# A change to a kernel

A Trainium2 kernel in raw Bass. Each change is traced through the code before it is run; then its result is given, and at the end why.

## The inputs

From the reference program:

~~~python
D_MODEL = 1024
BATCH = 1
SEQ = 256
DEPTH = 1
HEAD_DIM = 64
RWKV_HEADS = 8
RWKV_WIDTH = RWKV_HEADS * HEAD_DIM
MOBA_HEADS = 8
MOBA_WIDTH = MOBA_HEADS * HEAD_DIM
DECAY_LORA = 64
AAA_LORA = 64
GATE_LORA = 160
MOBA_BLOCK = 256
MOBA_TOPK = 3
Q_CHUNK = 64
ROT_DIM = HEAD_DIM // 4
ROPE_THETA = 500000.0
D_FF = 2816
CONV_WIDTH = 3
NORM_EPS = 1e-6
GN_EPS = 64e-5
N_BRANCH = 2
RWKV_IN = 3 * RWKV_WIDTH + DECAY_LORA + AAA_LORA + GATE_LORA
MOBA_IN = 3 * MOBA_WIDTH
GATE_IN = N_BRANCH * D_MODEL
IN_COLS = RWKV_IN + MOBA_IN + GATE_IN
DEPTH_2 = 2
CHUNK = 64
Q_BLOCK = 128
N_MIXERS = 2
N_HEADS = 16
D_ATT = N_HEADS * HEAD_DIM
SSM_GROUP = 16
D_SSM = D_MODEL
N_GROUPS = D_SSM // SSM_GROUP
STATE = 64
_FF_RAW = -(-8 * D_MODEL // 3)
D_FF_2 = -(-_FF_RAW // 256) * 256
N_FOX = (DEPTH_2 + 1) // 2
N_S5 = DEPTH_2 // 2
EPS = 1e-6
DT_MIN = 1e-3
DT_MAX = 1e-1
_drawn_inputs = setup_inputs
def setup_inputs(seed=0):
    out = dict(first_inputs(seed))
    for name, value in second_inputs(seed + 1).items():
        if name != "x":
            out[name + "_2"] = value
    return out
def setup_inputs(seed=0):
    import zlib
    import numpy as np
    out = dict(_drawn_inputs(seed))
    spreads = {}
    factors = {'w_decay_up': 5.408,
     'rwkv_ln_g': 5.681,
     'rwkv_ln_b': 4.033,
     'q_norm_g': 8.0,
     'k_norm_g': 8.0,
     'ffn_conv_b': 3.472,
     'fox_q_gain_2': 4.602,
     'fox_k_gain_2': 4.59,
     's5_lam_re_2': 8.0,
     's5_c_re_2': 2.684,
     's5_c_im_2': 2.681,
     'mix_post_gain_2': 2.981,
     'ffn_pre_gain_2': 2.71,
     'ffn_post_gain_2': 3.9}
    for name, (base, spread) in spreads.items():
        noise = np.random.default_rng([zlib.crc32(name.encode()), seed]).standard_normal(out[name].shape)
        drawn = base * np.exp(spread * noise) if base else spread * noise
        out[name] = jnp.asarray(drawn.astype(out[name].dtype))
    for name, factor in factors.items():
        out[name] = (out[name] * factor).astype(out[name].dtype)
    return out
~~~

## The kernel

This version passes the check below. Parts that the changes do not touch are left out, as marked.

~~~python
from contextlib import ExitStack
import numpy as np
import concourse.bass as bass
from concourse import mybir
ALU = mybir.AluOpType
ACT = mybir.ActivationFunctionType
F32 = mybir.dt.float32
F32R = mybir.dt.float32r
BF16 = mybir.dt.bfloat16
I32 = mybir.dt.int32
AX = mybir.AxisListType.X
P = 128
S = 256
D = 1024
# ... lines 15 to 17 left out
TAIL = 4
# ... lines 19 to 22 left out
def stream_plan():
# ... lines 24 to 31 left out
    plan += [("dn0", 22, 512), ("dn1", 22, 512)]
# ... lines 33 to 35 left out
    for l in range(2):
# ... lines 37 to 43 left out
        plan += [(f"{l}dn0", 22, 512), (f"{l}dn1", 22, 512)]
# ... lines 45 to 68 left out
    def done(self, sem, *event, by=1):
        n = self.counts[id(sem)] = self.counts.get(id(sem), 0) + by
        assert self.values.get(event, (sem, n)) == (sem, n), event
        self.values[event] = (sem, n)
        return sem
    def also(self, event, same_as):
        self.values[event] = self.values[same_as]
    def at(self, *event):
        return self.values[event]
# ... lines 78 to 81 left out
        self.done, self.also = marks.done, marks.also
    def at(self, *event):
        return None, 0
# ... lines 85 to 89 left out
    def wait_ge(self, sem, value):
        if self.seen.get(id(sem), 0) < value:
            self.eng.wait_ge(sem, value)
            self.seen[id(sem)] = value
# ... lines 94 to 100 left out
        self.name, self.free, self.held = name, (), False
# ... lines 102 to 104 left out
def slab_list():
    slabs = []
    for name, nk, w in stream_plan():
        if name == "sg0":
            slabs += [(f"sg{c}", kp, w) for h_ in range(2) for c in range(2) for kp in (2 * h_, 2 * h_ + 1)]
        elif name != "sg1":
            slabs += [(name, kp, w) for kp in range(nk // 2)]
    return slabs
SLABS = slab_list()
def order_of_work():
    order = []
    def emit(*piece):
        order.append(piece)
    wps = [Bank(("w", i)) for i in range(4)]
    tps = [Bank(("t", i)) for i in range(4)]
    at = {"load": 0, "split": 0, "use": 0, "piece": 0}
# ... lines 121 to 132 left out
    def load_next():
        if at["load"] < len(SLABS):
            emit("load", at["load"])
            at["load"] += 1
    def split_next():
        if at["split"] < len(SLABS):
# ... lines 139 to 145 left out
    def stream(name, nk, acts, after=None, banks=None):
        if banks is None:
# ... lines 148 to 150 left out
        def use(n, kp, j, sub, done):
            assert SLABS[n][0:2] == (name, kp), (SLABS[n], name, kp)
            k = 2 * kp + sub
            first, last = k == 0, k == nk - 1
            emit("product", name, n, k, j, banks[j].name, acts.name, acts.k0, first, last, done,
                 both_sides(acts.tok[k])[j], banks[j].free if first else ())
        def beside():
            for g in list(background):
                if next(g, g) is g:
                    background.remove(g)
        nkp = nk // 2
        whole_kp = nkp if after is None else nkp - TAIL
        for kp in range(whole_kp):
            n = at["use"]
            while at["split"] <= min(n + LOOK, len(SLABS) - 1):
# ... lines 166 to 177 left out
        if after is not None:
            assert not pending
            n0 = at["use"]
            while at["split"] < n0 + TAIL:
                split_next()
            for j in range(2):
                for m in range(TAIL):
# ... lines 185 to 196 left out
    def whole(gen):
        while True:
            try:
                next(gen)
            except StopIteration as e:
                return e.value
    def settle():
        while background:
            whole(background.pop(0))
# ... lines 206 to 220 left out
    def to_acts(src, ready, acts, nk, gain=None, k0=0, extra=(), kbs=None):
        for kb in kbs or range(nk // 2):
            b, p, k = bank(), new(), k0 + 2 * kb
            emit("to_acts", p, src, kb, acts.name, acts.k0 + k, gain and (gain[0], gain[1] + k), b.name, b.free,
                 [kb_of(ready[j], kb) for j in range(2)], extra)
            acts.tok[k] = acts.tok[k + 1] = ("lo_of", p, 1)
            if gain is not None:
                acts.tok[k] = ("lo_of", p, 0)
# ... lines 229 to 248 left out
        return tuple(e for part in ready for e in part) if isinstance(ready, list) else (ready,)
# ... lines 250 to 260 left out
    def take(dst, name, j, c0, w, func, b, extra=()):
        assert norm["tok"] is not None
        emit("take", dst, name, j, c0, w, func, b.name, norm["tok"], extra)
        b.free = (("take", name, j),)
    emit("eps")
# ... lines 266 to 298 left out
    def attention(kind, nh, qk_t, v_t, step, toks=None):
        ob = None
        toks = [] if toks is None else toks
# ... lines 302 to 327 left out
    for i, name in enumerate(("mq", "mk")):
        banks = whole(stream(name, 8, main))
# ... lines 330 to 341 left out
    banks = whole(stream("mv", 8, main))
# ... lines 343 to 352 left out
        done = ()
# ... lines 354 to 381 left out
        b.free = (("key_sqrt",),)
# ... lines 383 to 402 left out
    def rwkv_inputs():
        jobs = []
        def work():
            while jobs and next(jobs[0], jobs) is jobs:
                jobs.pop(0)
        last_z = []
        for name, dst, w, m0, then in (("wl", "lor", 288, 12, decay_prep), ("wk", "zk", 512, 4, key_prep),
                                       ("wr", "zr", 512, 0, None), ("wv", "zv", 512, 8, bonus_prep)):
            g = stream(name, 8, main)
# ... lines 412 to 415 left out
            banks = whole(g)
# ... lines 417 to 422 left out
            if then is not None:
# ... lines 424 to 434 left out
    def gate_groups():
        for g in range(4):
            banks = yield from stream(f"g{g}", 8, main)
# ... lines 438 to 452 left out
        b.free = (("key_tokens", name),)
# ... lines 454 to 488 left out
        b.free = (("U", c),)
# ... lines 490 to 503 left out
    def branch_b():
        for c in range(2):
            bb = yield from stream(f"bb{c}", 4, ybA)
# ... lines 507 to 513 left out
        b.free = (("y_centre", kb),)
# ... lines 515 to 519 left out
    b.free = (("y_sqrt",),)
# ... lines 521 to 524 left out
        b.free = (("y_scaled", kb),)
# ... lines 526 to 529 left out
    for c in range(2):
        ba = whole(stream(f"ba{c}", 4, ya))
# ... lines 532 to 535 left out
    def residual(stage, names, nk, acts, first, between=None):
# ... lines 537 to 539 left out
        banks = whole(stream(names[0], nk, acts))
        for j in range(2):
            add(0, j, banks)
        if between is not None:
            pending.append(between)
        whole(stream(names[1], nk, acts, {(0, TAIL - 1): lambda b_: add(1, 0, b_), (1, 1): lambda b_: first(),
                                          (1, TAIL - 1): lambda b_: add(1, 1, b_)}))
    x1 = [[(("x", f"wo{c}", j),) for c in range(2)] for j in range(2)]
    first, second = turnover(x1, "norm2_g", 0)
    residual("wo", ["wo0", "wo1"], 8, main, first)
# ... lines 550 to 555 left out
            held[u] = (bank(), bank())
            for part, b, dst, name, c0 in ((0, held[u][0], a_dst, a_name, ca), (1, held[u][1], b_dst, b_name, cb)):
                b.held = True
                emit("conv_T", i, u, part, dst, name, c0, b.name, b.free)
            if u == n - 1:
                at_free[0] = at_free[1] = (("conv_T", i, u, 0), ("conv_T", i, u, 1))
        def copy_a(u):
            b = held[u][0]
            emit("conv_a", i, u, b.name, aT_free[u])
            b.free, b.held = (("conv_a", i, u),), False
        def convolve(u):
            emit("convolve", i, u, cv_free[u])
            aT_free[u] = (("convolve", i, u),)
        def gate(u):
            b = held[u][1]
            emit("conv_gate", i, u, b.name)
            b.free, b.held = (("conv_gate", i, u),), False
        def low(u):
            emit("conv_lo", i, u)
            cv_free[u] = (("conv_lo", i, u),)
            k = 4 * i + 2 * u
            ffn.tok[k] = ffn.tok[k + 1] = ("conv_lo", i, u)
        stages = [across, copy_a, convolve, lambda u: emit("conv_gelu", i, u), gate, lambda u: emit("conv_hi", i, u), low]
        for step in range(len(stages) + n - 1):
            for u in range(n):
                if 0 <= step - u < len(stages):
                    stages[step - u](u)
            yield
    def take_group(dst, name, banks, extra):
        for j in range(2):
            take(dst, name, j, 0, 512, "Copy", banks[j], extra)
    for i in range(5):
        banks = whole(stream(f"ua{i}", 8, main, {(0, 0): lambda b_, f=second: f()} if i == 0 else None))
        take_group("at0", f"ua{i}", banks, at_free[0])
        banks = whole(stream(f"ub{i}", 8, main))
        settle()
        take_group("at1", f"ub{i}", banks, at_free[1])
        background.append(conv_tiles(i, 2, "at0", f"ua{i}", 0, "at1", f"ub{i}", 0))
    banks = whole(stream("ut", 8, main))
    take_group("at0", "ut", banks, at_free[0])
    settle()
    background.append(conv_tiles(5, 1, "at0", "ut", 0, "at0", "ut", 256))
    x2 = [[(("x", f"dn{c}", j),) for c in range(2)] for j in range(2)]
    x2_all = tuple(e for j in range(2) for c in range(2) for e in x2[j][c])
    first, second = turnover(x2, "mix_pre", 0, early=(0, 1))
    residual("dn", ["dn0", "dn1"], 22, ffn, first, lambda: to_acts("x", x2, main, 8, gain=("mix_pre", 0), kbs=[0, 1]))
    gains = [0]
    gain_free = [()]
    def postnorm(names, nk, acts, then=None, begun=None):
        i = gains[0]
# ... lines 606 to 622 stand in the diff
                emit("post_add", i, c, j)
        def half_way(banks):
            take_in(1, 0, banks)
            close(0)
# ... lines 627 to 635 stand in the diff
        return done, second
    def swiglu(l, second, then=None):
        ffn = Acts(f"f{l + 1}")
        sg_free = [(), ()]
        def groups(i, ready):
            to_acts(f"sg{i % 2}", ready, ffn, 4, k0=4 * i)
            sg_free[i % 2] = (ffn.tok[4 * i + 3],)
        for i in range(5):
            name, dst = f"{l}ug{i}", f"sg{i % 2}"
            banks = whole(stream(name, 8, main, {(0, 2): lambda b_: second()} if i == 0 else None))
            for j in range(2):
                take(dst, name, j, 0, 512, "Silu", banks[j], sg_free[i % 2])
            up = f"{l}uu{i}"
            banks = whole(stream(up, 8, main))
            for j in range(2):
                emit("gate_up", dst, name, up, j, 0, 512, banks[j].name)
                banks[j].free = (("gate_up", up, j),)
            pending.append(lambda i=i, up=up: groups(i, [("gate_up", up, j) for j in range(2)]))
        name = f"{l}ut"
        banks = whole(stream(name, 8, main))
        for j in range(2):
            take("sg1", name, j, 0, 256, "Silu", banks[j], sg_free[1])
            emit("gate_up", "sg1", name, name, j, 256, 256, banks[j].name)
            banks[j].free = (("gate_up", name, j),)
        to_acts("sg1", [("gate_up", name, j) for j in range(2)], ffn, 2, k0=20)
        return postnorm([f"{l}dn0", f"{l}dn1"], 22, ffn, then)
    emit("fox_start", x2_all)
    told = {}
    def forget_gates():
        for _ in range(4):
            yield
        emit("forget_split")
        yield
        b = bank()
        b.held = True
        emit("forget_mm", b.name, b.free, tuple(e for k in range(8) for e in both_sides(main.tok[k])))
        while norm["tok"] is None:
            yield
        emit("forget_row", b.name, norm["tok"])
        yield
        emit("forget_take", b.name)
        b.free, b.held = (("forget_take",),), False
        yield
        emit("forget", 0, None)
        yield
        emit("forget", 1, None)
        yield
        emit("forget", 2, None)
        yield
        emit("forget", 3, None)
# ... lines 686 to 693 left out
    for i, name in enumerate(("fq", "fk")):
        for c in range(2):
            banks = whole(stream(f"{name}{c}", 8, main, {(0, 0): lambda b_, f=second: f()} if name == "fq" and c == 0 else None))
# ... lines 697 to 700 left out
    b.free = (("forget_q",),)
# ... lines 702 to 718 left out
    for c in range(2):
        banks = whole(stream(f"fv{c}", 8, main))
# ... lines 721 to 723 left out
    def fox_gates():
        for c in range(2):
            banks = yield from stream(f"fg{c}", 8, main)
# ... lines 727 to 730 left out
    way_out = stream("fo0", 8, main)
# ... lines 732 to 751 left out
    fillers.append(fox_out())
    half = [0]
    def step4():
        half[0] += 1
        if half[0] % 3 == 0 or half[0] > 30:
            fill()
    fox_ready = tuple(qk_t) + (("forget_q",), ("forget_part", 2), ("chead",))
    attention("f", 16, fox_ready, tuple(("take", f"fv{c}", j) for c in range(2) for j in range(2)), step4, q_o)
    gated_heads(3)
    finish()
    next(way_out)
    to_acts("fq", gated_ready(3), main, 8, kbs=[3])
    x3, second = postnorm(["fo0", "fo1"], 8, main, ("ffn_pre", 0), way_out)
    x3_all = tuple(e for j in range(2) for c in range(2) for e in x3[j][c])
    emit("s5_loads", x3_all)
    def s5_tables():
        for i in range(5):
            emit("s5_columns", i, x3_all)
            yield
        emit("c_compact")
        yield
        for k in range(3):
            for i in range(3):
                emit("c_power", k, i)
                yield
        for i in range(4):
            b = bank()
            emit("a_rows", i, b.name, b.free)
            b.free = (("a_rows", i),)
            yield
        emit("s5_skip")
        for k in (2, 1, 0):
            for i in range(6):
                emit("b_power", k, i)
                yield
                if at["use"] < down_slab:
                    yield
        for g in range(4):
            for i in range(6):
                emit("s5_angle", g, i)
                if i % 2:
                    yield
        while at["use"] < sine_slab:
            yield
        for g in range(4):
            emit("s5_sines", g)
            yield
        while at["use"] < dead_slab:
            yield
        emit("c_zero")
        for k in range(3):
# ... lines 803 to 809 stand in the diff
    k_bank = [None]
    def local_weights():
        for p in range(5):
            if p < 4:
                b = bank()
                emit("b_turn", p, b.name, b.free)
                b.free = (("b_turned", p),)
            if p:
                if p % 2:
                    k_bank[0] = bank()
                    k_bank[0].held = True
                emit("k_build", p - 1, k_bank[0].name, k_bank[0].free)
                if p % 2 == 0:
                    emit("k_table", p // 2 - 1, k_bank[0].name)
                    k_bank[0].free = (("k_table", p // 2 - 1),)
                    k_bank[0].held = False
            yield
    us_ready = [[(("take", f"si{c}", j),) for c in range(2)] for j in range(2)]
    u_t = [[], []]
    si_banks = wps[2 * wpair[0]:2 * wpair[0] + 2]
    background.append(local_weights())
    banks = whole(stream("si0", 8, main, {(0, 2): lambda b_, f=second: f()}))
    for j in range(2):
        take("h", "si0", j, 0, 512, "Copy", banks[j])
    soon.append(lambda: u_t[0].extend(heads_T("h", "uT", 8, us_ready, kbs=[0, 1])))
    bu = {}
    def drive(m_):
        bs = [bank() for _ in range(4)]
        emit("drive", m_, [b.name for b in bs], [b.free for b in bs], tuple(u_t[m_]))
        for q in range(4):
            bu[4 * m_ + q] = bs[q]
            bs[q].held = True
    def turn(n):
        b = bu.pop(n)
        emit("s5_turn", n, b.name)
        b.free, b.held = (("turn_im", n),), False
    y_banks = [None, None]
    def near(m_, banks):
        y_banks[m_] = banks
        emit("s5_near", m_, [b.name for b in banks], [b.free for b in banks])
    def parts(kb):
        b = y_banks[kb // 2][kb % 2]
        emit("s5_parts", kb, b.name)
        b.free = (("s5_gelu", kb),)
        main.tok[2 * kb] = main.tok[2 * kb + 1] = ("s5_lo", kb)
    def split_to(n):
        while at["split"] < min(at["use"] + TAIL, n):
            split_next()
    g = stream("si1", 8, main)
    next(g)
    next(g)
# ... lines 861 to 873 left out
    banks = whole(g)
# ... lines 875 to 907 left out
    sg = [stream("sg0", 8, main, banks=si_banks)]
# ... lines 909 to 915 left out
    sg.append(stream("sg1", 8, main, banks=b2))
# ... lines 917 to 930 left out
        b.free = (("glu_y", kb),)
        main.tok[2 * kb] = main.tok[2 * kb + 1] = ("glu_lo", kb)
    sigmoids(0, whole(sg[0]))
# ... lines 934 to 936 left out
    sigmoids(1, whole(sg[1]))
# ... lines 938 to 946 left out
def place(nc, ctx):
# ... lines 948 to 954 left out
    t.x = sb("x", [P, 2, D])
    t.h = sb("h", [P, 2, D])
# ... lines 957 to 960 left out
    t.eps = sb("eps", [P, 4])
    t.st = sb("st", [P, 64])
    t.nt = sb("nt", [P, 4, 64])
    t.bank = {}
# ... lines 965 to 967 left out
    t.acts = {"a": (a_hi, a_lo)}
    with ExitStack() as s1:
# ... lines 970 to 987 left out
        t.mss = t.st[:, 8:40].rearrange("p (i j h) -> p i j h", i=2, j=2)
# ... lines 989 to 1019 left out
    def hidden(name, stack):
        t.acts[name] = (sb(name + "_hi", [P, 22, S], F32R, stack), sb(name + "_lo", [P, 22, S], F32R, stack))
    with ExitStack() as s3:
        hidden("f0", s3)
        t.at = [sb(f"at{i}", [P, 2, 512], F32, s3) for i in range(2)]
        t.aT = [sb(f"aT{i}", [P, 2, S], F32, s3) for i in range(2)]
        t.cv = [sb(f"cv{i}", [P, 2, S], F32, s3) for i in range(2)]
    t.gain = sb("gain0", [P, D])
    t.sqj = sb("sqj", [P, 512])
    with ExitStack() as s4:
        t.fq, t.fk, t.fv, t.fgt = (sb(name, [P, 2, D], F32, s4) for name in ("fq", "fk", "fv", "fgt"))
# ... lines 1031 to 1092 left out
def s5_unit(t, n):
# ... lines 1094 to 1096 left out
    tt = slice(16 * m_ + q, 16 * m_ + q + 13, 4)
    cosines, sines = (x[:, tt, :].unsqueeze(2).to_broadcast([P, 4, 2, 64]) for x in (t.ct, t.stb))
    return a, b, flat, cosines, sines, tt
def sync_program(eng, nc, t, s, m, A, out, order):
# ... lines 1101 to 1124 left out
    def load(n):
        name, kp, w = SLABS[n]
# ... lines 1127 to 1138 left out
    def load_gain(i, free):
        wait_all(free)
        fetch(t.gain[:, :], A["post"][i:i + 1, :].to_broadcast([P, D]), s.gain, "post_gain", i)
# ... lines 1142 to 1159 left out
def scalar_program(eng, nc, t, s, m, order):
    activate = nc.scalar.activation
# ... lines 1162 to 1170 left out
    def split(n):
        w = 2 * SLABS[n][2]
# ... lines 1173 to 1177 left out
    def to_acts(p, src, kb, acts, k, gain, b, freed, ready, extra):
        hi = t.acts[acts][0]
        act.wait_ge(*m.at("turned", p))
        wait_all(extra)
        if gain is None:
            activate(hi[:, k:k + 2, :], by2(t.bank[b][:, :]), ACT.Copy).then_inc(m.done(s.act_out, "hi_of", p, 1), 1)
            return
        for sub in range(2):
            activate(hi[:, k + sub, :], t.bank[b][:, sub * S:(sub + 1) * S], ACT.Copy, scale=vcol(t, gain[0], gain[1] + sub)).then_inc(
                m.done(s.act_out, "hi_of", p, sub), 1)
    @part
    def turn_side(p, j, kb, gname, g0, b, freed, ready):
        hi = t.acts["a"][0]
        act.wait_ge(*m.at("turned", p))
        for sub in range(2):
            k = 2 * kb + sub
            activate(hi[:, k, j * P:(j + 1) * P], t.bank[b][:, sub * P:(sub + 1) * P], ACT.Copy, scale=vcol(t, gname, g0 + k)).then_inc(
                m.done(s.act_out, "hi_of", p, sub), 1)
    @part
    def square_sum(r, j, waits):
        wait_all(waits)
        activate(t.h[:, j, :], t.x[:, j, :], ACT.Square, accum_out=t.st[:, j:j + 1]).then_inc(m.done(s.act_out, "square_sum", r, j), 1)
    @part
    def take(dst, name, j, c0, w, func, b, r, extra):
# ... lines 1202 to 1205 left out
        activate(t.dst[dst][:, j, c0:c0 + w], t.bank[b][:, 0:w], f, scale=t.st[:, 2 + j:3 + j]).then_inc(m.done(s.act_out, "take", name, j), 1)
# ... lines 1207 to 1225 left out
    def heads_T(p, src, dst, kb, gain, b, freed, ready, extra):
# ... lines 1227 to 1229 left out
        if dst == "uT":
            act.wait_ge(*m.at("grp", "0dn1", 1))
            activate(d.rearrange("p k (s j) -> p k s j", s=4), o3.rearrange("p k (j s) -> p k s j", s=4), ACT.Copy).then_inc(m.done(s.act_out, "heads_T", p), 1)
        elif gain is None:
            activate(d, o3, ACT.Copy).then_inc(m.done(s.act_out, "heads_T", p), 1)
        else:
            g = t.fgq[:, 0:1] if gain == "fgq" else vcol(t, "fox_g", 1)
            activate(d, o3, ACT.Copy, scale=g).then_inc(m.done(s.act_out, "heads_T", p), 1)
    @part
    def scored(kind, h_, b):
# ... lines 1240 to 1244 left out
        activate(prob[:, 0:P], t.bank[b][:, 0:P], ACT.Exp, bias=nb[:, 0:1], accum_out=rs[:, 0:1]).then_inc(m.done(s.act_out, "exp_0", kind, h_), 1)
        activate(prob[:, P:3 * P], t.bank[b][:, P:3 * P], ACT.Exp, bias=nb[:, 1:2], accum_out=rs[:, 1:2]).then_inc(
# ... lines 1247 to 1261 left out
    def lora_up(kb, banks, freed, z):
        for what, name in enumerate(("decay", "aaa", "gate")):
            for sub in range(2):
# ... lines 1265 to 1267 left out
                if what == 0:
                    activate(t.tm[:, i, :], o, ACT.Sigmoid, bias=vcol(t, "decay_bias", i)).then_inc(m.done(s.act_out, name, i), 1)
                elif what == 1:
                    activate(t.av[:, i, :], o, ACT.Sigmoid, bias=vcol(t, "aaa_bias", i)).then_inc(m.done(s.act_out, name, i), 1)
# ... lines 1272 to 1274 left out
    def decay_exp():
        act.wait_ge(*m.at("log_decay"))
        activate(t.Wn[:, :, :], t.Wp[:, :, 1:P + 1], ACT.Exp, scale=E05).then_inc(m.done(s.act_out, "Wn"), 1)
        act.wait_ge(*m.at("Wn"))
        activate(t.Wp[:, :, :], t.Wp[:, :, :], ACT.Exp, scale=-E05).then_inc(m.done(s.act_out, "Wp"), 1)
    @part
    def key_squares(z):
        wait_all(z)
        act.wait_ge(*m.at("cs", 3, 1))
        for i in range(4):
            activate(t.tm[:, i, :], t.zk[:, i, :], ACT.Square, scale=vcol(t, "k_k", i)).then_inc(m.done(s.act_out, "key_square", i), 1)
    @part
    def key_root(b, freed):
        act.wait_ge(*m.at("key_sums"))
        activate(t.r8[:, :], t.bank[b][0:8, 0:S], ACT.Sqrt).then_inc(m.done(s.act_out, "key_sqrt"), 1)
# ... lines 1290 to 1304 left out
        act.wait_ge(*m.at("left", c, l, g))
        if l == 5:
            activate(t.M1[64:P, 4 * g:4 * g + 4, 0:64], t.bank[b][64:P, 0:S].rearrange("p (h s) -> p h s", h=4), ACT.Copy).then_inc(
                m.done(s.act_out, "M1", c, l, g), 1)
            return
        activate(t.M1[:, 4 * g:4 * g + 4, :], by4(t.bank[b][:, :]), ACT.Copy).then_inc(m.done(s.act_out, "M1", c, l, g), 1)
    @part
    def right_side(c, banks, freed):
        for par in range(2):
            d = t.RU.rearrange("p (t a v) -> p t a v", t=4, a=2)[:, :, par, :]
            act.wait_ge(*m.at("right", c, par))
            activate(d, t.bank[banks[par]][:, 0:256].rearrange("p (t v) -> p t v", t=4), ACT.Copy).then_inc(m.done(s.act_out, "RU", c, par), 1)
    @part
    def solve(c, b, freed):
        act.wait_ge(*m.at("solve", c))
        activate(t.U, t.bank[b][:, :], ACT.Copy).then_inc(m.done(s.act_out, "U", c), 1)
    @part
    def rwkv_out(c, banks, freed):
        act.wait_ge(*m.at("rwkv_y", c))
        for u in range(2):
            r = slice(64 * u, 64 * u + 64)
            activate(t.Y[r, :, c * P:(c + 1) * P], t.bank[banks[u]][r, :].rearrange("p (t s) -> p t s", t=4), ACT.Copy).then_inc(
                m.done(s.act_out, "Y", c, u), 1)
    @part
    def y_square(kb):
        k2 = slice(2 * kb, 2 * kb + 2)
        act.wait_ge(*m.at("y_centre", kb))
        activate(t.Y2[:, k2, :], t.Y[:, k2, :], ACT.Square).then_inc(m.done(s.act_out, "y_square", kb), 1)
    @part
    def y_root(b, freed):
        act.wait_ge(*m.at("y_norms"))
        activate(t.r8[:, :], t.bank[b][0:8, 0:S], ACT.Sqrt, bias=t.eps[0:8, 1:2], scale=1.0 / 64).then_inc(m.done(s.act_out, "y_sqrt"), 1)
    @part
    def y_scale(kb, b, freed):
        act.wait_ge(*m.at("y", kb))
        act.wait_ge(*m.at("grp", "g3", 1))
        activate(t.acts["a"][0][:, 4 + 2 * kb:6 + 2 * kb, :], t.Y[:, 2 * kb:2 * kb + 2, :], ACT.Copy).then_inc(m.done(s.act_out, "y_hi", kb), 1)
    @part
    def conv_a(i, u, b, free):
        act.wait_ge(*m.at("conv_T", i, u, 0))
        wait_all(free)
        activate(t.aT[u][:, :, :], by2(t.bank[b][:, :]), ACT.Copy).then_inc(m.done(s.act_out, "conv_a", i, u), 1)
    @part
    def conv_gelu(i, u):
        act.wait_ge(*m.at("convolve", i, u))
        activate(t.cv[u][:, :, :], t.cv[u][:, :, :], ACT.Gelu).then_inc(m.done(s.act_out, "conv_gelu", i, u), 1)
    @part
    def conv_hi(i, u):
        k = 4 * i + 2 * u
        act.wait_ge(*m.at("conv_gate", i, u))
# ... lines 1355 to 1369 stand in the diff
        activate(t.wfh[:, :, :, :], t.wf[:, :, :].unsqueeze(2).to_broadcast([P, 8, 8, 16]), ACT.Copy).then_inc(m.done(s.act_out, "forget_wh"), 1)
    @part
    def forget_take(b):
        act.wait_ge(*m.at("forget_row"))
        activate(t.fc[:, 3, :], t.bank[b][0:16, S:2 * S], ACT.Copy).then_inc(m.done(s.act_out, "forget_root"), 1)
    @part
    def forget(i, b):
        f0, f1 = t.fc[:, 0, :], t.fc[:, 1, :]
        if i == 0:
            act.wait_ge(*m.at("forget_take"))
            activate(f0, f0, ACT.Identity, bias=vcol(t, "b_f", 0, 16)).then_inc(m.done(s.act_out, "forget_in"), 1)
        elif i == 1:
            act.wait_ge(*m.at("forget_abs"))
            activate(f1, f1, ACT.Exp, scale=-1.0).then_inc(m.done(s.act_out, "forget_exp"), 1)
        elif i == 2:
            act.wait_ge(*m.at("forget_exp"))
            act.wait_ge(*m.at("eps", 2))
            activate(f1, f1, ACT.Ln, bias=t.eps[0:16, 2:3]).then_inc(m.done(s.act_out, "forget_ln"), 1)
    @part
    def forget_q(b, freed):
        act.wait_ge(*m.at("forget_qT"))
        activate(t.cqt[:, :, :], t.bank[b][:, 0:32].rearrange("p (j h) -> p j h", j=2), ACT.Copy).then_inc(m.done(s.act_out, "forget_q"), 1)
    @part
    def s5_columns(i, x3):
        if i == 0:
            act.wait_ge(*m.at("con"))
            wait_all(x3)
            activate(t.pr[:, 0, :], vcols(t, "log_dt", 32), ACT.Exp).then_inc(m.done(s.act_out, "s5_dt"), 1)
            act.wait_ge(*m.at("s5_log_mag"))
            activate(t.pr[:, 1, :], t.pr[:, 9, :], ACT.Exp).then_inc(m.done(s.act_out, "s5_mag"), 1)
            activate(t.pr[:, 12, :], t.pr[:, 9, :], ACT.Exp, scale=4.0).then_inc(m.done(s.act_out, "s5_mag4"), 1)
        elif i == 2:
            act.wait_ge(*m.at("one_cos"))
            activate(t.pr[:, 14, :], t.pr[:, 10, :], ACT.Sin).then_inc(m.done(s.act_out, "cosine"), 1)
            act.wait_ge(*m.at("one_sin"))
            activate(t.pr[:, 15, :], t.pr[:, 9, :], ACT.Sin).then_inc(m.done(s.act_out, "sine"), 1)
    @part
    def c_compact():
        src = t.bt[1][:, :, :, :].rearrange("p k r g -> p (k r g)").rearrange("p (i r c) -> p i r c", i=32, r=2)
        act.wait_ge(*m.at("cz"))
        for g in range(2):
            rows, cols = slice(64 * g, 64 * g + 64), slice(16 * g, 16 * g + 16)
            activate(t.cc[0][rows, :, :, :], src[rows, :, :, cols], ACT.Copy).then_inc(m.done(s.act_out, "c_compact", g), 1)
    @part
    def a_rows(i, b, freed):
        act.wait_ge(*m.at("a_rows_mm", i))
        activate(t.bt[0][:, 2 * i:2 * i + 2, :, :], t.bank[b][:, :].rearrange("p (k r g) -> p k r g", k=2, r=2), ACT.Copy).then_inc(
            m.done(s.act_out, "a_rows", i), 1)
    @part
    def s5_sines(g):
# ... lines 1420 to 1425 left out
    def c_spread(k):
        act.wait_ge(*m.at("c_power", k))
        act.wait_ge(*m.at("slab", SLABS.index(("0dn1", 5, 512))))
# ... lines 1429 to 1453 left out
    def s5_parts(kb, b):
# ... lines 1455 to 1459 left out
        activate(t.acts["a"][0][:, 2 * kb:2 * kb + 2, :], y2, ACT.Copy).then_inc(m.done(s.act_out, "s5_hi", kb), 1)
# ... lines 1461 to 1465 left out
    def glu(kb, b, freed):
        act.wait_ge(*m.at("glu_y", kb))
        activate(t.acts["a"][0][:, 2 * kb:2 * kb + 2, :], t.uT[:, 2 * kb:2 * kb + 2, :], ACT.Copy).then_inc(m.done(s.act_out, "glu_hi", kb), 1)
# ... lines 1469 to 1471 left out
def vector_program(eng, nc, t, s, m, order):
    V = nc.vector
# ... lines 1474 to 1482 left out
    def after_last():
        dve.wait_ge(*m.last(s.dve_out))
    def rsqrt(dst, src, n, scale, add, *event):
        mm_, xh, tt = t.nt[:, 0, 0:n], t.nt[:, 1, 0:n], t.nt[:, 2, 0:n]
        y = t.nt[:, 3, 0:n]
        V.tensor_scalar(mm_, src, scale, add, ALU.mult, ALU.add).then_inc(m.done(s.dve_out, "rsqrt_m", *event), 1)
        V.tensor_scalar(xh, src, scale * 0.5, add * 0.5, ALU.mult, ALU.add).then_inc(m.done(s.dve_out, "rsqrt_half", *event), 1)
        dve.wait_ge(*m.at("rsqrt_m", *event))
        V.tensor_scalar(tt.bitcast(I32), mm_.bitcast(I32), 1, None, ALU.logical_shift_right).then_inc(m.done(s.dve_out, "rsqrt_bits", *event), 1)
        dve.wait_ge(*m.at("rsqrt_bits", *event))
        V.tensor_scalar(y.bitcast(I32), tt.bitcast(I32), -1.0, float(RSQ), ALU.mult, ALU.add).then_inc(m.done(s.dve_out, "rsqrt_y", *event), 1)
        for i in range(3):
            after_last()
            V.tensor_tensor(tt, y, y, ALU.mult).then_inc(m.done(s.dve_out, "rsqrt_square", i, *event), 1)
            after_last()
            V.tensor_tensor(tt, tt, xh, ALU.mult).then_inc(m.done(s.dve_out, "rsqrt_xy", i, *event), 1)
            after_last()
            V.scalar_tensor_tensor(dst if i == 2 else y, tt, 1.5, y, ALU.subtract, ALU.mult).then_inc(
                m.done(s.dve_out, *(event if i == 2 else ("rsqrt_step", i, *event))), 1)
    @part
    def split(n):
        w = 2 * SLABS[n][2]
# ... lines 1505 to 1508 left out
    def to_acts(p, src, kb, acts, k, gain, b, freed, ready, extra):
        hi, lo = t.acts[acts]
        if gain is None:
# ... lines 1512 to 1520 left out
    def turn_side(p, j, kb, gname, g0, b, freed, ready):
        hi, lo = t.acts["a"]
# ... lines 1523 to 1528 left out
    def root(r):
        for j in range(2):
            dve.wait_ge(*m.at("square_sum", r, j))
        rsqrt(t.st[:, 2:4], t.st[:, 0:2], 2, 1.0 / D, 1e-6, "root", r)
# ... lines 1533 to 1568 left out
    def head_roots(kind):
        dve.wait_ge(*m.at("head_sums", kind, 1, 0 if kind == "m" else 1, 1))
        if kind == "m":
            rsqrt(t.mrs[:, :], t.st[:, 8:40], 32, 1.0 / 64, 1e-6, "head_roots", "m")
        else:
            rsqrt(t.frr[:, :], t.fss[:, :], 64, 1.0 / 64, 1e-6, "head_roots", "f")
# ... lines 1575 to 1615 left out
    def heads_out(kind, q, ob):
# ... lines 1617 to 1620 left out
        V.reciprocal(r4, r4).then_inc(m.done(s.dve_out, "sums_inv", kind, q), 1)
# ... lines 1622 to 1637 left out
    def decay_scan(z):
        wait_all(z)
        V.memset(t.cs[:, :, 0:1], 0.0).then_inc(m.done(s.dve_out, "cs0"), 1)
        one = t.eps[:, 2:3].to_broadcast([P, P])
        dve.wait_ge(*m.at("decay", 3))
        dve.wait_ge(*m.at("eps", 2))
# ... lines 1644 to 1648 left out
    def decay_exp():
# ... lines 1650 to 1653 left out
        V.reciprocal(t.fac[:, 0, :], t.Wp[:, 1:8:2, 0]).then_inc(m.done(s.dve_out, "fac0"), 1)
# ... lines 1655 to 1657 left out
    def key_root(b, freed):
# ... lines 1659 to 1661 left out
        V.reciprocal(t.r8[:, :], t.r8[:, :]).then_inc(m.done(s.dve_out, "key_unit"), 1)
# ... lines 1663 to 1763 left out
    def y_root(b, freed):
        dve.wait_ge(*m.at("y_sqrt"))
        V.reciprocal(t.r8[:, :], t.r8[:, :]).then_inc(m.done(s.dve_out, "y_root"), 1)
# ... lines 1767 to 1769 left out
        dve.wait_ge(*m.at("y_spread", kb))
        dve.wait_ge(*m.at("y_gain", kb))
        V.tensor_tensor(y2, y2, by2(t.bank[b][:, :]), ALU.mult).then_inc(m.done(s.dve_out, "y_scaled", kb), 1)
        dve.wait_ge(*m.at("out_bias", 2 * kb + 1))
        after_last()
        V.tensor_tensor(y2, y2, t.bon[:, 2 * kb:2 * kb + 2, :], ALU.add).then_inc(m.done(s.dve_out, "y", kb), 1)
    @part
    def y_low(kb):
        hi, lo = t.acts["a"]
        k2 = slice(4 + 2 * kb, 6 + 2 * kb)
        dve.wait_ge(*m.at("y_hi", kb))
        V.tensor_tensor(lo[:, k2, :], t.Y[:, 2 * kb:2 * kb + 2, :], hi[:, k2, :].bitcast(F32), ALU.subtract).then_inc(
            m.done(s.dve_out, "y_low", kb), 1)
    @part
    def branch_a(c, j, b):
        d, t2 = t.h[:, j, c * 512:(c + 1) * 512], t.ua[2 * c + j]
        dve.wait_ge(*m.at("grp", f"ba{c}", j))
        dve.wait_ge(*m.at("take", f"g{c}", j))
        V.tensor_tensor(t2, t.bank[b][:, :], t.gates[:, j, c * 512:(c + 1) * 512], ALU.mult).then_inc(m.done(s.dve_out, "branch_a", c, j), 1)
        dve.wait_ge(*m.at("branch_b", c, j))
        after_last()
        V.tensor_tensor(d, d, t2, ALU.add).then_inc(m.done(s.dve_out, "branches", c, j), 1)
    @part
    def add_residual(name, c, j, b):
        xs = t.x[:, j, c * 512:(c + 1) * 512]
        dve.wait_ge(*m.at("grp", name, j))
        V.tensor_tensor(xs, xs, t.bank[b][:, :], ALU.add).then_inc(m.done(s.dve_out, "x", name, j), 1)
    @part
    def convolve(i, u, cvfree):
        dve.wait_ge(*m.at("conv_a", i, u))
        wait_all(cvfree)
        for sub in range(2):
            k = 4 * i + 2 * u + sub
            a_, c_ = t.aT[u][:, sub, :], t.cv[u][:, sub, :]
            w0, w1, w2, bi = (vcol(t, n_, k) for n_ in ("conv_w0", "conv_w1", "conv_w2", "conv_b"))
            V.tensor_scalar(c_, a_, w2, bi, ALU.mult, ALU.add).then_inc(m.done(s.dve_out, "tap_2", i, u, sub), 1)
            after_last()
            V.scalar_tensor_tensor(c_[:, 1:S], a_[:, 0:S - 1], w1, c_[:, 1:S], ALU.mult, ALU.add).then_inc(m.done(s.dve_out, "tap_1", i, u, sub), 1)
            after_last()
            event = ("convolve", i, u) if sub else ("convolve_0", i, u)
            V.scalar_tensor_tensor(c_[:, 2:S], a_[:, 0:S - 2], w0, c_[:, 2:S], ALU.mult, ALU.add).then_inc(m.done(s.dve_out, *event), 1)
    @part
    def conv_gate(i, u, b):
        dve.wait_ge(*m.at("conv_gelu", i, u))
        dve.wait_ge(*m.at("conv_T", i, u, 1))
        V.tensor_tensor(t.cv[u][:, :, :], t.cv[u][:, :, :], by2(t.bank[b][:, :]), ALU.mult).then_inc(m.done(s.dve_out, "conv_gate", i, u), 1)
    @part
    def conv_lo(i, u):
        hi, lo = t.acts["f0"]
        k = 4 * i + 2 * u
        dve.wait_ge(*m.at("conv_hi", i, u))
# ... lines 1821 to 1841 stand in the diff
        dve.wait_ge(*m.at("post_root", i, j))
        dve.wait_ge(*m.at("post_times", i, c, j))
        V.scalar_tensor_tensor(xs, hs, t.st[:, 46 + j:47 + j], xs, ALU.mult, ALU.add).then_inc(m.done(s.dve_out, "post", i, c, j), 1)
    @part
    def gate_up(dst, name, up, j, c0, w, b):
        d = t.dst[dst][:, j, 0:w]
        dve.wait_ge(*m.at("grp", up, j))
        dve.wait_ge(*m.at("take", name, j))
        V.scalar_tensor_tensor(d, t.bank[b][:, c0:c0 + w], t.st[:, 2 + j:3 + j], d, ALU.mult, ALU.mult).then_inc(
            m.done(s.dve_out, "gate_up", up, j), 1)
    @part
    def fox_start(x2):
        wait_all(x2)
        V.tensor_scalar(t.fgq[:, :], vcol(t, "fox_g", 0), 0.125, None, ALU.mult).then_inc(m.done(s.dve_out, "fgq"), 1)
    f0, f1, f2, f3 = (t.fc[:, i, :] for i in range(4))
    @part
    def forget_split():
        dve.wait_ge(*m.at("forget_wh"))
        V.tensor_tensor(t.wfl[:, :, :, :], t.wf[:, :, :].unsqueeze(2).to_broadcast([P, 8, 8, 16]), t.wfh[:, :, :, :].bitcast(F32), ALU.subtract).then_inc(m.done(s.dve_out, "forget_wl"), 1)
    @part
    def forget_take(b):
        dve.wait_ge(*m.at("forget_mm"))
        dve.wait_ge(*m.at("forget_root"))
        V.tensor_tensor(f0, t.bank[b][0:16, 0:S], f3, ALU.mult).then_inc(m.done(s.dve_out, "forget_take"), 1)
    @part
    def forget(i, b):
        if i == 0:
            dve.wait_ge(*m.at("forget_in"))
            V.scalar_tensor_tensor(f1, f0, -1.0, f0, ALU.mult, ALU.max).then_inc(m.done(s.dve_out, "forget_abs"), 1)
        elif i == 2:
            dve.wait_ge(*m.at("forget_in"))
            V.tensor_scalar(f0, f0, 0.0, None, ALU.min).then_inc(m.done(s.dve_out, "forget_min"), 1)
        elif i == 3:
            dve.wait_ge(*m.at("forget_ln"))
            dve.wait_ge(*m.at("forget_min"))
            V.tensor_tensor(f0, f0, f1, ALU.subtract).then_inc(m.done(s.dve_out, "log_forget"), 1)
        elif i == 4:
            dve.wait_ge(*m.at("log_forget"))
            V.tensor_tensor_scan(f2, t.eps[0:16, 2:3].to_broadcast([16, S]), f0, 0.0, ALU.mult, ALU.add).then_inc(
                m.done(s.dve_out, "forget_sums"), 1)
            after_last()
            V.tensor_scalar(f3, f2, -1.0, None, ALU.mult).then_inc(m.done(s.dve_out, "forget_rest", -1), 1)
    @part
    def forget_part(i):
        dve.wait_ge(*m.at("forget_rest", i - 1))
        dve.wait_ge(*m.at("cparts0"))
        V.tensor_copy(t.cparts[32 * i:32 * i + 16, :], f3).then_inc(m.done(s.dve_out, "forget_part", i), 1)
    @part
    def forget_rest(i):
        dve.wait_ge(*m.at("forget_part", i))
# ... lines 1892 to 1902 left out
    def s5_columns(i, x3):
# ... lines 1904 to 1932 left out
        elif i == 3:
# ... lines 1934 to 1944 left out
            V.reciprocal(den, den).then_inc(m.done(s.dve_out, "inv_den"), 1)
# ... lines 1946 to 1998 left out
    def c_power3():
# ... lines 2000 to 2003 left out
        dve.wait_ge(*m.at("grp", "0dn1", 1))
# ... lines 2005 to 2065 left out
    def s5_parts(kb, b):
        hi, lo = t.acts["a"]
# ... lines 2068 to 2071 left out
    def glu(kb, b, freed):
        hi, lo = t.acts["a"]
# ... lines 2074 to 2082 left out
def gpsimd_program(eng, nc, t, s, m, order):
# ... lines 2084 to 2093 left out
    def eps():
        for i, v in enumerate((1e-6, 64e-5, 1.0, 0.0)):
            G.memset(t.eps[:, i:i + 1], v).then_inc(m.done(s.pool_out, "eps", i), 1)
# ... lines 2097 to 2182 left out
    def c_zero():
        pool.wait_ge(*m.at("slab", SLABS.index(("0dn1", 5, 512))))
# ... lines 2185 to 2191 left out
    def c_power3():
        pool.wait_ge(*m.at("grp", "0dn1", 1))
# ... lines 2194 to 2199 left out
        for i in range(2):
            first = t.rd[i].rearrange("p (k r j) -> p (k r) j", k=4, r=2)[:, :, 0:1]
            pool.wait_ge(*m.last(s.pool_out))
            G.memset(first, 0.0).then_inc(m.done(s.pool_out, "decay_zero", i), 1)
    @part
    def s5_angle(g, i):
        c, st = t.ct[:, 8 * g:8 * g + 8, :], t.stb[:, 8 * g:8 * g + 8, :]
        if i == 0:
            pool.wait_ge(*m.at("b_power", 0))
            G.tensor_tensor(st, wide(t.pr[:, 13, 8 * g:8 * g + 8], 64), const(t, "iota", 64).unsqueeze(1).to_broadcast([P, 8, 64]),
                            ALU.mult).then_inc(m.done(s.pool_out, "angle", g), 1)
        elif i == 1:
            pool.wait_ge(*m.at("angle_round", g))
            G.tensor_tensor(st, st, c, ALU.subtract).then_inc(m.done(s.pool_out, "angle_rest", g), 1)
# ... lines 2214 to 2237 left out
def tensor_program(eng, nc, t, s, m, order):
# ... lines 2239 to 2250 left out
    def product(name, n, k, j, b, acts, k0, first, last, done, ready, freed):
        w, sub = SLABS[n][2], k % 2
        wh, wl = (a[:, sub * w:(sub + 1) * w] for a in (t.whi[n % NH], t.wlo[n % NR]))
        xh, xl = (a[:, k0 + k, j * P:(j + 1) * P] for a in t.acts[acts])
# ... lines 2255 to 2258 left out
        T.matmul(o, xh, wh, start=first, stop=False)
        T.matmul(o, xl, wh, start=False, stop=False)
        mm = T.matmul(o, xh, wl, start=False, stop=last)
# ... lines 2262 to 2276 left out
    def to_acts(p, src, kb, acts, k, gain, b, freed, ready, extra):
# ... lines 2278 to 2290 left out
    def scores(kind, i, banks, freed, ready):
# ... lines 2292 to 2294 left out
        for j in range(2):
            for u in range(2):
                wait_all(freed[u])
                r, nk = slice(64 * u, 64 * u + 64), P * (j + 1)
                T.matmul(t.bank[banks[u]][:, P * j:P * j + nk], qT[r, i, j * P:(j + 1) * P], kT[r, i, 0:nk], start=j == 0, stop=False)
        for u in range(2):
            o, h_ = t.bank[banks[u]], 2 * i + u
            if kind == "f":
                for j in range(2):
                    nk = P * (j + 1)
                    T.matmul(o[:, P * j:P * j + nk], t.chead[0:96, h_:h_ + 1].to_broadcast([96, P]), t.cparts[0:96, 0:nk], start=False, stop=False)
# ... lines 2306 to 2544 left out
    def forget_mm(b, freed, ready):
# ... lines 2546 to 2548 left out
        o, (ah, al) = t.bank[b][:, 0:S], t.acts["a"]
# ... lines 2550 to 2556 left out
    def forget_row(b, r):
        pe.wait_ge(*m.at("root", r))
        for j in range(2):
            mm = T.matmul(t.bank[b][0:16, S + j * P:S + (j + 1) * P], t.st[:, 2 + j:3 + j].to_broadcast([P, 16]), t.con[:, 0:P], start=True, stop=True)
# ... lines 2561 to 2661 left out
        self.pe_sums, self.pe_side = make("pe_sums"), make("pe_side")
        self.act_hi, self.act_out = make("act_hi"), make("act_out")
        self.dve_lo, self.dve_out = make("dve_lo"), make("dve_out")
# ... lines 2665 to 2723 left out
def arrays_of(inputs):
    I = {k: np.asarray(v) for k, v in inputs.items()}
# ... lines 2726 to 2796 left out
    for name, nk, w in stream_plan():
        a = src[name]
        assert a.shape == (nk * P, w), (name, a.shape)
        out["w_" + name] = a.reshape(nk // 2, 2, P, w).transpose(0, 2, 1, 3).reshape(nk // 2, P, 2 * w)
    return {k: np.ascontiguousarray(v) for k, v in out.items()}
def kernel(**inputs):
# ... lines 2803 to 2807 left out
    out = nc.dram_tensor("out_x", (S, D), F32, kind="ExternalOutput").ap()
    program(nc, A, out)
    r = run_bass_kernel_spmd(nc, [{"in_" + k: a for k, a in arrays.items()}], core_ids=[0])
    return r.results[0]["out_x"].reshape(1, S, D)
~~~

## The check

Each version is built for the chip and then run in the instruction-level simulator with its race detector on. The run must end, and the outputs must be finite and agree with the reference within bounds. A version can fail by a data race, a semaphore race, a deadlock, NaN or inf, wrong values, a read of memory that it has not written, or a refusal by the build. The simulator fills memory that was never written with NaN and refuses most reads of bytes that still belong to an earlier tile. The race detector takes semaphore waits and drains, with what follows from them, as order. Queue order serves between TensorE's matmuls and transposes, except in the row-tile case below; on another engine it does not order a compute instruction's write after an earlier compute instruction's read, whatever the distance. It also counts as data races, when nothing orders them, two engines on one PSUM bank and 32-partition quadrant, reads included; two matmuls from different row tiles of one tiling mode into one bank and quadrant; and two Pool instructions in which different Q7 cores both read or both write the same 16 partitions, the cores being counted from each operand's start partition. A wait on an engine's compute instruction covers its earlier compute instructions. Most reads of SBUF or PSUM bytes last written under another tensor's name are refused, padding included.

## Change 1, to the kernel above

~~~diff
--- before.py
+++ after.py
@@ -606,17 +606,11 @@
         gains[0] += 1
         emit("load_gain", i, gain_free[0])
         done = [[(("post", i, c, j),) for c in range(2)] for j in range(2)]
-        def take_in(c, j, banks, between=None):
+        def take_in(c, j, banks):
             b = banks[j]
-            if between is None:
-                emit("post_square", i, names[c], c, j, b.name, False)
-                emit("post_times", i, names[c], c, j, b.name, True)
-                b.free = (("post_times", i, c, j),)
-            else:
-                emit("post_times", i, names[c], c, j, b.name, False)
-                between()
-                emit("post_square", i, names[c], c, j, b.name, True)
-                b.free = (("post_square", i, c, j),)
+            emit("post_square", i, names[c], c, j, b.name)
+            emit("post_times", i, names[c], c, j, b.name)
+            b.free = (("post_square", i, c, j), ("post_times", i, c, j))
         def close(j):
             emit("post_root", i, j)
             for c in range(2):
@@ -627,9 +621,11 @@
         banks = whole(begun or stream(names[0], nk, acts))
         for j in range(2):
             take_in(0, j, banks)
+        for j in range(2):
+            emit("post_bias", i, j)
         first, second = turnover(done, *then) if then is not None else (lambda: None, None)
-        banks = whole(stream(names[1], nk, acts, {(0, TAIL - 1): half_way}))
-        take_in(1, 1, banks, first)
+        banks = whole(stream(names[1], nk, acts, {(0, TAIL - 1): half_way, (1, 2): lambda b_: first()}))
+        take_in(1, 1, banks)
         close(1)
         gain_free[0] = tuple(("post_times", i, c, j) for c in range(2) for j in range(2))
         norm["h"] = tuple(("post", i, c, j) for c in range(2) for j in range(2))
@@ -803,7 +799,7 @@
             emit("c_spread", k)
             yield
     down_slab = SLABS.index(("0dn0", 0, 512))
-    sine_slab, dead_slab = down_slab + 14, SLABS.index(("0dn1", 6, 512)) + 1
+    sine_slab, dead_slab = down_slab + 3, SLABS.index(("0dn1", 6, 512)) + 1
     background.append(s5_tables())
     x4, second = swiglu(0, second, ("mix_pre", 8))
     settle()
@@ -1355,15 +1351,24 @@
         activate(t.acts["f0"][0][:, k:k + 2, :], t.cv[u][:, :, :], ACT.Copy).then_inc(m.done(s.act_out, "conv_hi", i, u), 1)
     last_square = []
     @part
-    def post_square(i, name, c, j, b, after_times):
+    def post_square(i, name, c, j, b):
         act.wait_ge(*m.at("grp", name, j))
         if last_square:
             act.wait_ge(*m.at(*last_square[-1]))
-        if after_times:
-            act.wait_ge(*m.at("post_times", i, c, j))
         activate(t.sqj[:, :], t.bank[b][:, :], ACT.Square, accum_out=t.st[:, 40 + 2 * j + c:41 + 2 * j + c]).then_inc(
             m.done(s.act_out, "post_square", i, c, j), 1)
         last_square[:] = [("post_square", i, c, j)]
+    @part
+    def post_bias(i, j):
+        if j == 0:
+            act.wait_ge(*m.at("eps", 3))
+            activate(t.st[:, 54:55], t.eps[:, 0:1], ACT.Sqrt, bias=t.eps[:, 0:1], scale=1.0).then_inc(m.done(s.act_out, "root_table", i), 1)
+    @part
+    def post_root(i, j):
+        act.wait_ge(*m.at("post_square", i, 1, j))
+        act.wait_ge(*m.at("post_bias", i, j))
+        activate(t.st[:, 48 + j:49 + j], t.st[:, 41 + 2 * j:42 + 2 * j], ACT.Sqrt, bias=t.st[:, 50 + j:51 + j], scale=1.0 / D).then_inc(
+            m.done(s.act_out, "post_sqrt", i, j), 1)
     @part
     def forget_split():
         act.wait_ge(*m.at("wf"))
@@ -1821,21 +1826,29 @@
         V.tensor_tensor(lo[:, k:k + 2, :], t.cv[u][:, :, :], hi[:, k:k + 2, :].bitcast(F32), ALU.subtract).then_inc(
             m.done(s.dve_out, "conv_lo", i, u), 1)
     @part
-    def post_times(i, name, c, j, b, after_square):
+    def post_times(i, name, c, j, b):
         cols = slice(c * 512, (c + 1) * 512)
         dve.wait_ge(*m.at("grp", name, j))
         dve.wait_ge(*m.at("post_gain", i))
-        if after_square:
-            dve.wait_ge(*m.at("post_square", i, c, j))
         V.tensor_tensor(t.h[:, j, cols], t.bank[b][:, :], t.gain[:, cols], ALU.mult).then_inc(m.done(s.dve_out, "post_times", i, c, j), 1)
     @part
+    def post_bias(i, j):
+        dve.wait_ge(*m.at("post_square", i, 0, j))
+        V.tensor_scalar(t.st[:, 50 + j:51 + j], t.st[:, 40 + 2 * j:41 + 2 * j], 1.0 / D, 1e-6, ALU.mult, ALU.add).then_inc(
+            m.done(s.dve_out, "post_bias", i, j), 1)
+    @part
     def post_root(i, j):
-        a = t.st[:, 44 + j:45 + j]
-        for c in range(2):
-            dve.wait_ge(*m.at("post_square", i, c, j))
+        a, xh, y, tt = (t.st[:, c + j:c + j + 1] for c in (44, 52, 48, 56))
+        dve.wait_ge(*m.at("post_square", i, 1, j))
         V.tensor_tensor(a, t.st[:, 40 + 2 * j:41 + 2 * j], t.st[:, 41 + 2 * j:42 + 2 * j], ALU.add).then_inc(m.done(s.dve_out, "post_sum", i, j), 1)
-        after_last()
-        rsqrt(t.st[:, 46 + j:47 + j], a, 1, 1.0 / D, 1e-6, "post_root", i, j)
+        dve.wait_ge(*m.at("post_sum", i, j))
+        V.tensor_scalar(xh, a, -0.5 / D, -0.5e-6, ALU.mult, ALU.add).then_inc(m.done(s.dve_out, "post_half", i, j), 1)
+        dve.wait_ge(*m.at("post_sqrt", i, j))
+        V.reciprocal(y, y).then_inc(m.done(s.dve_out, "post_guess", i, j), 1)
+        dve.wait_ge(*m.at("post_guess", i, j))
+        V.scalar_tensor_tensor(tt, y, y, xh, ALU.mult, ALU.mult).then_inc(m.done(s.dve_out, "post_error", i, j), 1)
+        dve.wait_ge(*m.at("post_error", i, j))
+        V.scalar_tensor_tensor(t.st[:, 46 + j:47 + j], tt, 1.5, y, ALU.add, ALU.mult).then_inc(m.done(s.dve_out, "post_root", i, j), 1)
     @part
     def post_add(i, c, j):
         hs, xs = t.h[:, j, c * 512:(c + 1) * 512], t.x[:, j, c * 512:(c + 1) * 512]
~~~

### Trace

1. The diff, hunk by hunk.
   - `take_in` loses `between`. It now always emits `post_square` then `post_times` on one bank, and `b.free` holds both events.
   - Two `post_bias` pieces are emitted after the c = 0 takes. `first` moves into the stream hook `(1, 2)`.
   - `sine_slab` goes from `down_slab + 14` to `down_slab + 3`.
   - Scalar `post_square` loses its `post_times` wait. New scalar pieces `post_bias` and `post_root` use `t.st` columns 54, 48+j, 50+j and 41+2j.
   - Vector `post_times` loses its `post_square` wait. A new `post_bias` writes 50+j, and `post_root` is rewritten on columns 44, 46, 48, 52 and 56 (+j).

2. Emission for postnorm i = 0, names `fo0`, `fo1`. `take_in(0, 0)` emits `post_square(0, "fo0", 0, 0, B0)` and `post_times(0, "fo0", 0, 0, B0)`, with B0 = `banks[0].name`. `take_in(0, 1)` does the same on B1. `half_way` does it for c = 1, j = 0 on the second pair, and the last `take_in(1, 1, banks)` on the other bank. Each bank thus has one ScalarE reader and one VectorE reader.
   The old code gave the second reader a wait on the first in both orders: `if after_times:` on the scalar side and `if after_square:` on the vector side. Both waits are deleted.

3. Question: does anything still order the two readers of B0?
   ScalarE runs `act.wait_ge(*m.at("grp", name, j))`, then, if `last_square` is filled, a wait on its own preceding square, then reads `t.bank[b][:, :]`. For the first trip `last_square` is empty, so only `grp` remains.
   VectorE runs `dve.wait_ge(*m.at("grp", name, j))` and `dve.wait_ge(*m.at("post_gain", i))`, then reads `t.bank[b][:, :]`. `post_gain` is the completion of the DMA in `load_gain`, issued by sync after `wait_all(free)`, with `gain_free[0]` equal to `()` at i = 0. Nothing in that path waits on `post_square(0, 0, 0)`, which needs `grp` first.
   In the other direction, the square waits on no vector event of this bank. So the two reads of B0, all 128 partitions and 512 fp32 columns, both follow `grp` and are otherwise unordered.

4. Does it matter that both only read? The Trainium skill's PSUM page says two different engines on one bank and quadrant at once raise `PSUM_COLLISION`, with ScalarE-read against VectorE-read included, and that colliding readers mostly get wrong data. The check counts the pair as a data race, reads included. The suspicion of step 3 therefore stands as a fault, in all four quadrants of B0.

5. A middle trip: c = 0, j = 1 on B1. The square waits `("post_square", 0, 0, 0)` through `last_square`, an event of ScalarE itself. The times piece waits `grp` and `post_gain`. No vector piece emitted so far waits on any square: `post_bias` with `dve.wait_ge(*m.at("post_square", i, 0, j))` comes only after both takes. B1 has the same unordered pair.
   Last trip, c = 1, j = 1: VectorE has by then waited `post_square(i, 1, 0)` in `post_root(i, 0)`, but that is the other bank's square, and `post_square(i, 1, 1)` comes later. The pair is again unordered.

6. Is the bank reused too early? `b.free = (("post_square", i, c, j), ("post_times", i, c, j))` makes the next writer wait for both readers. That part holds.

7. `post_bias` on Vector reads `t.st[:, 40 + 2j]`, written by the `accum_out` of `post_square(i, 0, j)`, after a wait on that event, and writes 50+j. Scalar `post_root` waits `post_square(i, 1, j)` and `post_bias`, reads 41+2j and 50+j, and writes 48+j. The bias is a `[P, 1]` SBUF operand, which ScalarE takes. Producers and waits match.

8. Vector `post_root`: `a` (44+j) is the sum of squares. `xh` (52+j) = -0.5·(a/D + 1e-6). `y` (48+j) starts as the scalar engine's sqrt(sq1/D + sq0/D + 1e-6), read after the wait on `post_sqrt`, and is inverted. `tt` (56+j) = y·y·xh, and the result is (tt + 1.5)·y. This is one Newton step for the reciprocal root, with the right sign. Each dependent instruction has a wait on its producer.
   The `reciprocal` in place writes `y` only after `post_sqrt`. The columns end at 57 of 64. Other users of 48 to 57 may sit in lines left out, so this is not settled for them.

9. Could the new pieces deadlock? ScalarE's `post_root(i, j)` needs the vector `post_bias`, emitted earlier. The vector `post_root` needs `post_sqrt` from the scalar part of the same piece, which needs only square and bias. No cycle appears.
   `root_table` waits `eps` 3, which covers the earlier Pool memset of `eps` column 0, and writes column 54, read by nobody printed. Its effect is to bring Sqrt into the active tables early.

10. The hook `(1, 2)` runs `first()` after `(0, TAIL - 1)`, where TAIL = 4, so `half_way` with `close(0)` precedes it in emission. `first` may need `post(i, c, 0)` for j = 0, which `close(0)` provides through `post_root` and `post_add`. The body of `turnover` is left out, so this is only consistent with the printed lines.
    With `then` equal to None, `first` is `lambda: None`, and the hook's call is harmless.

11. `sine_slab` moves only a loop threshold: `while at["use"] < sine_slab: yield`. The four `s5_sines` pieces are still emitted after all `s5_angle` pieces. The scalar waits in `s5_sines` are left out, so whether the earlier place meets another tensor's bytes cannot be shown.

12. Weighing. The pair of steps 3 to 5 is met in the first postnorm, at `fo0`, j = 0, and recurs on every bank of every postnorm. No schedule orders it, since both engines become ready on the same `grp`, apart from a gain load that carries no order to the square. No other fault has been shown. The forecast is a PSUM bank conflict between `post_square` and `post_times`, reported as a data race.

Verdict before the run: it fails with a data race (chance of passing: 3 in 100).

### Result

The version failed with a data race.

~~~text
PsumBankConflict: PSUM bank conflict (core 0): DVE READ(wps0) and the earlier Activation READ(wps0) both use PSUM bank 0, partitions 0-31, and nothing orders them: the earlier instruction is Activation instruction #467 and engine DVE is only synchronized with Activation instructions through #466.
Prior Instruction I-1692 : ACT Activation wait:S[pe_sums]>=200 out=[dt.float32@sqj_set:[[512, 128], [1, 512]], dt.float32@st_set+40:[[64, 128], [1, 1]]] in=[dt.float32@wps0_set:[[512, 128], [1, 512]], 0, 1, 0] func=ActivationFunctionType.Square  update:S[act_out]++1
Current Instruction I-3812 : DVE TensorTensor wait:S[gain_in]>=16 out=[dt.float32@h_set:[[2048, 128], [1, 512]]] in=[dt.float32@wps0_set:[[512, 128], [1, 512]], dt.float32@gain0_set:[[1024, 128], [1, 512]]] op=AluOpType.mult  update:S[dve_out]++1
~~~

## Trying a fix

Step 3 of the trace found this fault. The message's DVE read of `wps0` is `post_times`, whose only shown wait is `gain_in` at 16. The earlier Activation #467 is `post_square`, behind `pe_sums` at 200. DVE is synchronized only through #466, so one more wait, on that square, must order the pair.

~~~diff
--- before.py
+++ after.py
@@ -1831,4 +1831,5 @@
         dve.wait_ge(*m.at("grp", name, j))
         dve.wait_ge(*m.at("post_gain", i))
+        dve.wait_ge(*m.at("post_square", i, c, j))
         V.tensor_tensor(t.h[:, j, cols], t.bank[b][:, :], t.gain[:, cols], ALU.mult).then_inc(m.done(s.dve_out, "post_times", i, c, j), 1)
     @part
~~~

`take_in` always emits the square first, so one vector wait orders the two readers on every bank of every postnorm. The square waits only for its product group and an earlier square, so no cycle arises. The new root, the early table load and the hook at `(1, 2)` stay. The risk is a second fault that this one hid: the sine pieces now come eleven slabs earlier, and the bodies of `s5_sines` and `turnover` are left out. That keeps the chance below certainty. Chance of passing: 77 in 100.

The patched version passed the check.

The run bears out the added wait and shows no second fault in the simulator; the patched version was not run on a chip. The wait cures the fault: the two reads can no longer overlap, and the square always comes first. A wait of `post_square` on `post_times`, with `post_times` emitted first, would order the pair too. "eleven slabs earlier" is the move of the threshold `sine_slab`; the pieces also follow `s5_angle`.

## Why change 1 failed

The rule is the one on the Trainium skill's PSUM page: two engines on one bank and 32-partition quadrant at once collide, reads included. Before the change, the second reader waited on the first in either order, through `if after_square:` or `if after_times:`. A chip would be harmed where the reads overlap, since colliding readers mostly get wrong data. This kernel on a chip: not run.

The trace in hindsight. Steps 3 and 4 decided it, and the message confirms them. Step 2 holds as well: the kernel before the change had a wait for each order.

The patched version keeps the rewritten `post_root`, `post_bias`, the hook `(1, 2)` and the moved `sine_slab`, and it passed. That settles for the simulator the doubts of steps 8, 10 and 11, which rested partly on left-out lines and said so. Step 6 holds by the code: `b.free` names both readers, and the patched version keeps that line. With the added wait, `post_times` completing implies that `post_square` completed, so the passing run does not test whether the first of the two events is needed.

To carry over. When a change drops the waits between two engines that both read one PSUM bank and quadrant, check that the remaining waits, direct or through other events, still order them; read against read at the same time is a collision too.
